# A change to a kernel

A Trainium2 kernel in Tile. Each change is traced through the code before it is run; then its result is given, and at the end why.

## The inputs

From the reference program:

~~~python
D_MODEL = 1024
BATCH = 1
SEQ = 2048
DEPTH = 2
GRID_W = 64
CTX_LEN = 256
EPS = 1e-6
POOL_GROUPS = 4
POOL_WINDOWS = (2, 4, 8, 16)
POOL_WIDTH = D_MODEL // 4
POOL_GROUP_DIM = POOL_WIDTH // POOL_GROUPS
HEAD_DIM = 128
N_Q_HEADS = (D_MODEL - POOL_WIDTH) // HEAD_DIM
N_KV_HEADS = 2
ATT_WIDTH = N_Q_HEADS * HEAD_DIM
KV_WIDTH = N_KV_HEADS * HEAD_DIM
Q_BLOCK = 128
ROPE_THETA = 10000.0
ROPE_FREQS = HEAD_DIM // 4
EVEN_SPLITS = (POOL_WIDTH, 2 * POOL_WIDTH, 2 * POOL_WIDTH + ATT_WIDTH,
               2 * POOL_WIDTH + ATT_WIDTH + KV_WIDTH, 2 * POOL_WIDTH + ATT_WIDTH + 2 * KV_WIDTH)
EVEN_IN = 2 * POOL_WIDTH + 2 * ATT_WIDTH + 2 * KV_WIDTH
EVEN_MIX = POOL_WIDTH + ATT_WIDTH
HY_ORDER = 2
HY_WIDTH = 3 * D_MODEL // 4
HY_EMB = 33
HY_BANDS = (HY_EMB - 1) // 2
HY_HIDDEN = 64
HY_DECAY_TARGET = 1e-2
HY_FAST_DECAY = 0.3
HY_SLOW_DECAY = 1.5
FN_WIDTH = D_MODEL - HY_WIDTH
ODD_IN = (HY_ORDER + 2) * HY_WIDTH + 2 * FN_WIDTH
ODD_MIX = HY_WIDTH + FN_WIDTH
~~~

The reference program's inputs, by name, type and shape:

~~~text
x: float32 [1, 2048, 1024]
c: float32 [1, 1024]
ctx: float32 [1, 256, 1024]
c_ctx: float32 [1024]
w_mod: float32 [2, 1024, 3072]
b_mod: float32 [2, 3072]
norm_g: float32 [2, 1024]
ev_w_in: float32 [1, 1024, 2560]
ev_w_out: float32 [1, 1024, 1024]
pool_w: float32 [1, 4, 64, 64]
pool_scale: float32 [1, 256]
q_norm_g: float32 [1, 128]
k_norm_g: float32 [1, 128]
od_w_in: float32 [1, 1024, 3584]
od_w_out: float32 [1, 1024, 1024]
hy_conv_w: float32 [1, 3, 2304]
hy_conv_b: float32 [1, 2304]
hy_w1: float32 [1, 33, 64]
hy_b1: float32 [1, 64]
hy_w2: float32 [1, 64, 64]
hy_b2: float32 [1, 64]
hy_w3: float32 [1, 64, 3072]
hy_freq: float32 [1, 64]
hy_skip: float32 [1, 2, 768]
fn_w: float32 [1, 256, 256]
final_g: float32 [1024]
~~~

## The kernel

This version passes the check below. Parts that the changes do not touch are left out, as marked.

~~~python
import heapq
import math
from contextlib import ExitStack
import numpy as np
import concourse.bass as bass
import concourse.tile as tile
from concourse import mybir
from concourse._compat import with_exitstack
from concourse.masks import make_identity
F32 = mybir.dt.float32
F32R = mybir.dt.float32r
AF = mybir.ActivationFunctionType
# ... lines 13 to 16 left out
P = 128
D = 1024
KD = D // P
L = 2048
CTX = 256
NB = L // 512
EPS = 1e-6
HD = 128
# ... lines 25 to 28 left out
SCALE = HD ** -0.5
EV_IN = 2560
OD_IN = 3584
HW_ = 768
NCH = HW_ // P
# ... lines 34 to 39 stand in the diff
    "S2 S1 S4 T0 D S3 p S0 M T1 V3 E1 F E0 V4 E3 E4 N T2 T3 E2 Z T4",
    "T0 S0 S1 S3 T1 S2 T2 S4 M V0 E0 V1 E1 E3 F T3 V2 E2 E4 Z T4",
]
PK1 = {"c": 0, "c_ctx": 8, "b0": 16, "b1": 40, "g0": 64, "g1": 72, "ps": 80}
PK2 = {"cw": 0, "cb": 54, "skip": 72, "fr": 84}
PK = (PK1, PK2, PK1)
# ... lines 46 to 48 left out
def constants():
# ... lines 50 to 62 left out
    n2 = np.arange(N2, dtype=f64)
# ... lines 64 to 88 left out
    edge = np.ones((2, P, 16))
    for gi, win in enumerate(WINDOWS):
# ... lines 91 to 98 left out
    for gi, win in enumerate(WINDOWS):
# ... lines 100 to 106 left out
def fft16(v, X, T, inv, s=None):
    C = X.shape[3]
    R, I = (16, 0) if inv else (0, 16)
# ... lines 110 to 112 left out
    def at(A, start, *dims):
        a = A if isinstance(A, bass.AP) else A[:]
        return bass.AP(a.tensor, a.offset + start * C, [a.ap[0]] + [[x * C, n] for x, n in dims] + [[1, C]])
    ops = []
    def put(dst, fn):
        ops.append((fn, 0.07 + 1.05e-3 * math.prod(dst.shape[1:])))
# ... lines 119 to 132 left out
    add, sub = ALU.add, ALU.subtract
# ... lines 134 to 194 left out
def tile_net(ctx, tc, i, k, out, keep=None):
    nc = tc.nc
    v, s, g, pe, sy = nc.vector, nc.scalar, nc.gpsimd, nc.tensor, nc.sync
    keep = {} if keep is None else keep
    def pool(stack, name, bufs=1, space=None, **kw):
        if space is not None:
            kw["space"] = space
        return stack.enter_context(tc.tile_pool(name=name, bufs=bufs, **kw))
    def mv(dst, src, eng=None):
        (eng or sy).dma_start(dst.bitcast(F32) if dst.dtype == F32R else dst, src.bitcast(F32) if src.dtype == F32R else src)
    dr = pool(ctx, "dr", 1, DRAM)
    def dram(name, shape, dt=F32):
        t = dr.tile(list(shape), dt, name=name)
        keep[name] = t
        return t
    qT = [[dram(f"qT{h}{x}", (P, L)) for x in "hl"] for h in range(NH)]
    kTd = [[dram(f"kT{h}{x}", (P, NKEY)) for x in "hl"] for h in range(NKV)]
    vd = [dram(f"v{x}", (NKEY, NKV * HD)) for x in "hl"]
    sg0 = [dram(f"sg0_{m}", (P, L)) for m in range(8)]
    av = [dram(f"av{m}", (P, L)) for m in range(2)]
    y0d = dram("y0", (KD, P, L))
    x1d = dram("x1", (L, D))
    h1T = [[dram(f"h1T{b}_{m}", (P, 2, 512)) for m in range(KD)] for b in range(NB)]
    ud = [dram(f"u{m}", (P, L)) for m in range(18)]
    sg1 = [dram(f"sg1_{m}", (P, L)) for m in range(8)]
    fid = [dram(f"fi{m}", (P, L)) for m in range(2)]
    y1d = [dram(f"y1{x}", (len(kks), P, L)) for x, kks in (("e", EARLY), ("l", LATE))]
    def y1_part(kk):
        n, kks = (0, EARLY) if kk in EARLY else (1, LATE)
        return y1d[n][kks.index(kk)]
# ... lines 225 to 230 stand in the diff
    cp = pool(ctx, "cp")
    ident = cp.tile([P, P], F32, name="ident")
    make_identity(nc, ident)
    ones = cp.tile([P, P], F32, name="ones")
    g.memset(ones, 1.0)
    col1 = cp.tile([P, P], F32, name="col1")
    col2 = cp.tile([P, P], F32, name="col2")
# ... lines 238 to 241 left out
    def split_to(src, hi, lo, hi_eng, lo_eng):
        if hi_eng is s:
            s.copy(hi, src)
        else:
            hi_eng.tensor_copy(hi, src)
        lo_eng.tensor_sub(lo, src, hi.bitcast(F32))
    def mm3(acc, ah, al, bh, bl, first, last):
        pe.matmul(acc, ah, bh, start=first, stop=False)
        pe.matmul(acc, ah, bl, start=False, stop=False)
        pe.matmul(acc, al, bh, start=False, stop=last)
    class Event:
        t = None
    class Lane:
        def __init__(self):
            self.todo, self.free, self.ready, self.wait = [], 0.0, 0.0, None
        def add(self, gen):
            self.todo.append(gen)
        def took(self, now, us):
            self.free = max(self.free, now) + us
        def upto(self, now, t):
            any_ = False
            while self.todo:
# ... lines 264 to 271 left out
                if got is None:
                    self.todo.pop(0)
                elif isinstance(got, Event):
                    self.wait = got
                else:
                    self.took(now, got[0])
                    self.ready = self.free + got[1]
            return any_
    class Jobs:
# ... lines 281 to 283 left out
        def lane(self):
            self.lanes.append(Lane())
            return self.lanes[-1]
        def at(self, t, us, fn):
            heapq.heappush(self.later, (t, self.n, us, fn))
            self.n += 1
        def store(self, dst, src):
            self.late.append((dst, src))
# ... lines 292 to 294 left out
        def pump(self):
            more = True
            while more:
                more = False
                if self.later and self.later[0][0] <= self.now:
# ... lines 300 to 302 left out
                    more = True
# ... lines 304 to 309 left out
        def until(self, done):
            self.pump()
            while not done():
                times = [self.later[0][0]] if self.later else []
                for ln in self.lanes:
                    if ln.todo and (ln.wait is None or ln.wait.t is not None):
                        w = ln.ready if ln.wait is None else max(ln.ready, ln.wait.t)
                        times.append(max(ln.free, w) - self.ahead)
                self.flush()
                self.now = max(self.now, min(times))
                self.pump()
# ... lines 321 to 323 left out
    def load_wout(sp, wp, w, kks, dst, gb, wait=4.0, eng=sy, ve=v):
# ... lines 325 to 329 left out
        for x, kk in enumerate(kks):
# ... lines 331 to 333 left out
            raw = raws.pop(x)
            ve.tensor_mul(raw, raw, gb)
            wh = wp.tile([P, D], F32R, tag=f"woh{kk}", name=f"woh{kk}")
            wl = wp.tile([P, D], F32R, tag=f"wol{kk}", name=f"wol{kk}")
            s.copy(wh, raw)
            yield 1.2, 3.0
            ve.tensor_sub(wl, raw, wh.bitcast(F32))
            dst[kk] = wh, wl
            yield 1.2, 0.0
    def load_gate(wp, n):
        gb = wp.tile([P, D], F32, tag="gate", name=f"gate{n}", bufs=1)
        sy.dma_start(gb, gated[n].rearrange("(o a) b -> o (a b)", o=1).to_broadcast([P, D]))
        return gb
    def rstd_steps(sp, ss, n, tag, scale):
        var = sp.tile([P, n], F32, tag=tag + "va", name=tag + "va")
        v.tensor_scalar(out=var, in0=ss, scalar1=scale, scalar2=EPS, op0=ALU.mult, op1=ALU.add)
# ... lines 350 to 356 left out
        v.tensor_scalar(out=sd, in0=sd, scalar1=-0.5, scalar2=1.5, op0=ALU.mult, op1=ALU.add)
        v.tensor_mul(r, r, sd)
        yield r
    def normed_steps(sp, xs):
        nt = len(xs)
        ss = sp.tile([P, nt], F32, tag="ss", name="ss")
        for t in range(nt):
            jk = sp.tile([P, D], F32, tag="jk", name="jk", bufs=1)
            s.activation(jk, xs[t], AF.Square, accum_out=ss[:, t : t + 1])
        yield 0.0, 1.0 * nt
        for r in rstd_steps(sp, ss, nt, "n", 1.0 / D):
            if type(r) is tuple:
                yield r
        for t in range(nt):
            v.tensor_scalar(out=xs[t], in0=xs[t], scalar1=r[:, t : t + 1], scalar2=None, op0=ALU.mult)
        yield 0.7 * nt + 0.6, 0.5
    def modulated_steps(sp, pp, xs, gs, sh, emit, lo_eng):
        nt = len(xs)
        w = nt * P
        for m in range(KD):
            pt = pp.tile([P, 512], F32, tag="tp", name="tp")
            for t in range(nt):
                pe.transpose(pt[:, t * P : (t + 1) * P], xs[t][:, m * P : (m + 1) * P], ident)
            hf = sp.tile([P, 512], F32, tag="hf", name="hf")
            s.activation(hf[:, :w], pt[:, :w], AF.Identity, bias=sh[:, m : m + 1], scale=gs[:, m : m + 1])
# ... lines 382 to 394 stand in the diff
        eng.dma_start(raw, bass.AP(w.tensor, w.offset + kk * P * OD_IN + m0 * P, [[OD_IN, P], [(m1 - m0) * P, 2], [1, P]]))
    with ExitStack() as st, tc.manual_schedule(engines=EVERY):
        sp = pool(st, "a_sb", 2)
        wp = pool(st, "a_w", 16)
        pm = pool(st, "a_ps", 4, PSUM)
# ... lines 400 to 404 left out
        def load_tb(tb):
            if tb % 2 == 0:
                xt = sp.tile([P, 4, D], F32, tag="xt", name="xt", bufs=1)
# ... lines 408 to 418 left out
        def weights(c0, dst):
            raws = []
            for kk in range(KD + 4):
                if kk < KD:
                    raw = wp.tile([P, 256], F32, tag="raw", name="raw", bufs=6)
                    sy.dma_start(raw, i["ev_w_in"][0, kk * P : (kk + 1) * P, c0 : c0 + 256])
                    raws.append(raw)
                if kk > 3:
                    wh = wp.tile([P, 256], F32R, tag="wh", name="wh")
                    wl = wp.tile([P, 256], F32R, tag="wl", name="wl")
                    split_to(raws.pop(0), wh, wl, s, g)
                    dst.append((wh, wl))
                    yield 0.8, 0.0
        def norm_parts(xs):
            ss = sp.tile([P, 4], F32, tag="ss", name="ss")
            for t in range(4):
                jk = sp.tile([P, D], F32, tag="jk", name="jk", bufs=1)
                s.activation(jk, xs[t], AF.Square, accum_out=ss[:, t : t + 1])
                yield
            for r in rstd_steps(sp, ss, 4, "n", 1.0 / D):
                yield
            for t in range(4):
                v.tensor_scalar(out=xs[t], in0=xs[t], scalar1=r[:, t : t + 1], scalar2=None, op0=ALU.mult)
                if t == 1:
                    yield
        with ExitStack() as s2:
# ... lines 445 to 461 left out
            w1 = hc_.tile([66, P], F32, name="hw1")
            w2 = hc_.tile([P, P], F32, name="hw2")
# ... lines 464 to 472 left out
            for n, name in enumerate(("hy_freq", "hy_b1", "hy_b2")):
                src = i[name]
# ... lines 475 to 511 left out
                acc = pm.tile([P, 512], F32, tag="acc", name="macc")
# ... lines 513 to 540 left out
            def hidden(src, w):
                accs = []
                for b in range(2):
                    accs.append(pm.tile([P, 512], F32, tag="acc", name="facc"))
# ... lines 545 to 589 left out
            for half in range(2):
                h4 = hd2[half * 64 : half * 64 + 64].rearrange("p (a b) -> p a b", a=8)
                up, dn = slice(4 * half, 4 * half + 4), slice(4 - 4 * half, 8 - 4 * half)
# ... lines 593 to 600 left out
        hp = pool(st, "a_h", 18)
        class Aside:
            def __init__(self):
                self.todo, self.free, self.ready = [], 0.0, 0.0
            def add(self, gen):
                self.todo.append(gen)
# ... lines 607 to 616 left out
            def until(self, gen=None):
                while self.todo if gen is None else gen in self.todo:
                    self.step()
        now = [0.0]
# ... lines 621 to 625 left out
        def turn(xs, gs, sh, tiles, lo_eng=(v, v)):
# ... lines 627 to 690 left out
        def modulation():
# ... lines 692 to 698 left out
            def sums(blk):
                ac = acs.pop(blk)
                for e in range(2):
                    at = 2 * blk + e
                    pe.matmul(mc[:, at : at + 1], ac[:, e * P : (e + 1) * P], ones[:, 0:1], start=True, stop=True)
# ... lines 704 to 736 left out
        def mixer():
            invw = sp.tile([P, 2], F32, name="invw", bufs=1)
            sy.dma_start(invw, k["invw"])
            for m in range(2):
# ... lines 741 to 746 left out
                src = av[m].rearrange("p (a b) -> p a b", a=N2)
# ... lines 748 to 752 left out
                for c in range(2):
# ... lines 754 to 766 left out
                    w0, w1 = WINDOWS[2 * m], WINDOWS[2 * m + 1]
                    lo_s, hi_s = 8 - w1 // 2, 24 + w1 // 2
                    wid, cur = 1, u
                    while wid < w1:
                        hi_s -= wid
                        pr = slice(0, P) if wid < w0 else slice(64, P)
                        mid = (lo_s + hi_s) // 2
# ... lines 774 to 789 left out
                        acc = pm.tile([P, 512], F32, tag="acc", name="pacc")
                        pe.matmul(acc, bd, u[:, 8 + 8 * b : 16 + 8 * b, :].rearrange("p a b -> p (a b)"), start=True, stop=True)
                        y = sp.tile([P, 512], F32, tag="ev", name="py", bufs=3)
                        v.scalar_tensor_tensor(out=y.rearrange("p (a b) -> p a b", a=8), in0=acc.rearrange("p (a b) -> p a b", a=8), scalar=col1[:, PK1["ps"] + m : PK1["ps"] + m + 1],
                                               in1=sg[:, 8 * b : 8 * b + 8, c0 : c0 + 64],
                                               op0=ALU.mult, op1=ALU.mult)
# ... lines 796 to 799 left out
            acc = pm.tile([P, 512], F32, tag="acc", name="acc")
# ... lines 801 to 804 left out
        def cols(hT, w, m):
            acc = pm.tile([P, 512], F32, tag="acc", name="acc")
            cl = slice(m * P, (m + 1) * P)
# ... lines 808 to 810 left out
        def heads_part(hT, w, nt, tb, nm, dst, col0, accs=None):
# ... lines 812 to 816 left out
            for t in range(nt):
                acc = accs[t] if accs else rows(hT, w, t)
                s.copy(raw[:, t].rearrange("p h d -> p (h d)"), acc[:, :256])
                for h in range(2):
                    jk = sp.tile([P, HD], F32, tag="qjk", name="qjk", bufs=1)
# ... lines 822 to 827 left out
        def v_part(hT, w, nt, key0, accs=None):
# ... lines 829 to 838 left out
        def c_part(hT, w, mts, tb):
            for m, (kind, n) in enumerate(mts):
                acc = cols(hT, w, m)
                ev = sp.tile([P, 512], F32, tag="ev", name="ev", bufs=3)
# ... lines 843 to 871 left out
        accs = [pm.tile([P, 512], F32, tag="acc", name="acc") for _ in range(4)]
# ... lines 873 to 957 left out
        sp = pool(st, "f_u", 1, side="right")
# ... lines 959 to 1054 left out
        acc = pm.tile([P, 512], F32, tag="acc", name="oacc")
# ... lines 1056 to 1058 left out
    with ExitStack() as st:
        ptp = pool(st, "b_pt", 6)
        vp = pool(st, "b_v", 1)
        sp = pool(st, "b_sb", 2)
# ... lines 1063 to 1069 left out
        def load_k(kv):
# ... lines 1071 to 1073 left out
            for c in range(5):
                cl = slice(c * 512, c * 512 + span(c))
# ... lines 1076 to 1106 left out
        def scores(B, c):
# ... lines 1108 to 1112 left out
            cl = slice(c * 512, c * 512 + n)
# ... lines 1114 to 1163 left out
        def store():
            while stores:
                mv(*stores.pop())
# ... lines 1167 to 1238 left out
        with tc.manual_schedule(engines=EVERY):
# ... lines 1240 to 1252 left out
            before = None
            for n in range(len(blocks)):
# ... lines 1255 to 1258 left out
                for what in BLOCK[odd + 2 * len(ready)].split():
# ... lines 1260 to 1262 left out
                    elif x == "p":
                        next(prep, None)
                    elif x == "T":
                        turned(cur, c)
                    elif x == "V" and (odd and c < 3 or before):
                        values(key if odd and c < 3 else before, c)
                    elif x == "D" and before:
                        diagonals(before)
                    elif x == "N" and before:
                        finish(before)
                    elif nxt and x in "SMEZ":
                        if x == "S":
                            scores(nxt, c)
                        elif x == "M":
                            highest(nxt)
                        elif x == "E":
# ... lines 1279 to 1283 left out
                if odd:
                    before = key
                else:
                    if n == len(blocks) // 2:
                        load_v(1)
                    store()
                    prefetch(n + 4)
            values(before, 3)
            values(before, 4)
            diagonals(before)
            finish(before)
            store()
            while queue:
                fill()
    def squares(sp, pj, xs, tag="tp"):
        nt = len(xs)
        s2 = sp.tile([P, nt, 2], F32, tag="s2", name="s2")
        for t in range(nt):
            for x in range(2):
                jk = pj.tile([P, 512], F32, tag=tag, name="jk")
                s.activation(jk, xs[t][:, x * 512 : (x + 1) * 512], AF.Square, accum_out=s2[:, t, x : x + 1])
        yield 0.0, 1.3 * nt
        ss = sp.tile([P, nt], F32, tag="ss", name="ss")
        v.tensor_reduce(out=ss, in_=s2, axis=AX.X, op=ALU.add)
        for r in rstd_steps(sp, ss, nt, "n", 1.0 / D):
            if type(r) is tuple:
# ... lines 1310 to 1324 stand in the diff
    hts1 = {}
    def load_h(x):
        if x < len(STEPS):
            _, tb, kk = STEPS[x]
            y = x // GS * GS * 2 - 1 - x
            if x >= GS and x % GS <= HL:
# ... lines 1331 to 1336 left out
    def load_w(x):
        if x < len(STEPS) and x % GS < KD:
            gi, _, kk = STEPS[x]
            w = wts[gi, kk] = d_w.tile([P, 2, 4, P], F32R, tag="w", name="dw")
            mv(w.rearrange("p x a b -> p (x a b)"), wid[gi][kk].rearrange("p x a -> p (x a)"))
    with ExitStack() as st, tc.manual_schedule(engines=EVERY):
        sp = pool(st, "c_sb", 2)
        hp = pool(st, "c_h", 8)
        wp = pool(st, "c_w", 1)
        ep = pool(st, "c_e", 3)
# ... lines 1347 to 1351 left out
        jobs = Jobs()
        dve, ctl = jobs.lane(), jobs.lane()
        def load_xs(tb, x):
            x2 = sp.tile([P, 2, D], F32, tag="xt", name="cxt", bufs=4)
# ... lines 1356 to 1358 left out
        def split_y(t):
            if t < 16:
                src = ys.pop(t)
                y = yps[1].tile([P, 2, KD, P], F32R, tag="y", name="y2")
                s.copy(y[:, 0], src)
                v.tensor_sub(y[:, 1], src, y[:, 0].bitcast(F32))
                dve.took(jobs.now, 1.1)
# ... lines 1366 to 1371 left out
        def first_weights():
            for n, mt in enumerate(FIRST):
                for x in range(2):
                    kl = slice(4 * x, 4 * x + 4)
                    raw = ep.tile([P, 4, P], F32, tag="ev", name="craw")
                    sy.dma_start(raw, i["od_w_in"][0, x * 512 : (x + 1) * 512, mt * P : (mt + 1) * P].rearrange("(k p) c -> p k c", p=P))
# ... lines 1378 to 1380 left out
                if n == 0:
                    xs[1] = [load_xs(1, x) for x in range(2)]
        hts, free, turned_ = {}, {-1: Event()}, {}
        free[-1].t = 0.0
        def turn_one(tb, m):
# ... lines 1386 to 1392 stand in the diff
            dve.took(jobs.now, 1.1)
            hts[tb].append((h[:, 0], h[:, 1]))
            jobs.store(h1T[tb][m], h)
            if m < KD - 1:
                jobs.at(jobs.now + 1.6, 0.43, lambda: turn_one(tb, m + 1))
            else:
                turned_[tb].t = jobs.now + 1.5
                if tb + 2 < NB:
                    xs[tb + 2] = [load_xs(tb + 2, x) for x in range(2)]
        def norm(tb):
# ... lines 1403 to 1406 left out
            for t in range(4):
                v.tensor_scalar(out=slabs[t], in0=slabs[t], scalar1=r[:, t : t + 1], scalar2=None, op0=ALU.mult)
# ... lines 1409 to 1411 left out
        def project0(tb):
            accs = [pp.tile([P, 512], F32, tag=f"acc{n}", name=f"cacc{n}") for n in range(4)]
            for ns in ((0, 1, 2, 3),) if tb < NB - 1 else ((0,), (1,), (2,), (3,)):
                for kk in range(KD):
                    jobs.until(lambda: turned_[tb].t is not None or len(hts[tb]) > kk + C_EARLY)
                    hi, lo = hts[tb][kk]
                    for n in ns:
                        mm3(accs[n], ws[n][0][:, kk, :], ws[n][1][:, kk, :], hi, lo, kk == 0, kk == KD - 1)
                    if kk < KD - 1:
                        jobs.pe(0.65 * len(ns))
# ... lines 1422 to 1434 stand in the diff
            u = per.tile([P, N2, P], F32, tag="u", name="u0")
            z = per.tile([P, N2, P], F32, tag="ct", name="z0")
            X = per.tile([P, 2, N2, P], F32, tag="B", name="X0")
            u0.append(u)
            Xs[0] = X
            w0, w1, w2, wb = (col2[:, x : x + 1] for x in (0, 18, 36, PK2["cb"]))
            for tb in range(2):
                yield columns[tb]
                sy.dma_start(u[:, 4 * tb : 4 * tb + 4, :], ud[0][:, tb * 512 : (tb + 1) * 512].rearrange("p (a b) -> p a b", a=4))
            yield 0.0, FIRST_Z
            def turn(slots):
# ... lines 1446 to 1448 left out
                zT = sp.tile([P, 4, P], F32, tag="zT", name="czT")
                s.copy(zT[:, : len(slots)], pt[:, : len(slots)])
                jobs.at(jobs.now + 1.3, 0.44 * len(slots), lambda: mm(slots, zT))
            def mm(slots, zT):
                for x in range(0, len(slots), 2):
                    acc = pm.tile([P, 2, 2, P], F32, tag="acc", name="ca")
                    for q in range(2):
                        for r in range(2):
                            pe.matmul(acc[:, r, q, :], dft[:, slots[x + q], r, :], zT[:, x + q, :], start=True, stop=True)
                    to = slice(slots[x], slots[x] + 2) if slots[x] < 15 else slice(15, None, -15)
                    s.copy(X[:, :, to, :], acc)
            def add(dst, src, w):
                v.scalar_tensor_tensor(out=dst, in0=src, scalar=w, in1=dst, op0=ALU.mult, op1=ALU.add)
            for tb, a, b, sets in ((1, 1, 7, ((1, 2, 3, 4), (5, 6))), (2, 7, 11, ((7, 8, 9, 10),)),
                                   (3, 11, 16, ((11, 12, 13, 14), (15, 0)))):
                yield columns[tb]
                s.activation(z[:, a:b], u[:, a:b], AF.Identity, bias=wb, scale=w1)
                if tb == 3:
                    s.activation(z[:, 0], u[:, 0], AF.Identity, bias=wb, scale=w1)
                yield 0.0, 0.5 + 0.12 * (b - a)
                add(z[:, a:b], u[:, a - 1 : b - 1], w0)
                if tb < 3:
                    add(z[:, a:b], u[:, a + 1 : b + 1], w2)
                else:
                    add(z[:, a : b - 1], u[:, a + 1 : b], w2)
                    add(z[:, 15, : P - 1], u[:, 0, 1:], w2)
                    add(z[:, 0, 1:], u[:, 15, : P - 1], w0)
                    add(z[:, 0], u[:, 1], w2)
# ... lines 1477 to 1486 left out
        tiles = {}
# ... lines 1488 to 1502 left out
        for tb in range(NB):
# ... lines 1504 to 1518 left out
            if tb == NB - 1:
                woside.close()
                per = pool(tables, "e_c", 1, side="right")
# ... lines 1522 to 1526 left out
                jobs.lane().add(next_weights())
            if tb:
                project0(tb - 1)
        for x in range(HL):
            load_h(x)
        project0(NB - 1)
        jobs.finish()
        for mt in FIRST:
            udone[mt].t = 0.0
    QK, QU = (g, sy, s)[QSEL % 3], (g, sy, s)[QSEL // 3]
    with ExitStack() as st, tc.manual_schedule(engines=EVERY):
        bp = pool(st, "e_b", 2)
        sp = pool(st, "e_sb", 2)
        ct = pool(st, "e_ct", 3)
        it = pool(st, "e_it", 1)
        idft = it.tile([P, N2, 2, P], F32, name="idft")
        took = [1]
        def third():
            took[0] += 1
            return (bp if (took[0] - 1) % 3 else per).tile([P, 2, N2, P], F32, tag="B", name=f"gB{took[0]}")
        p1 = pool(st, "e_p1", 2, PSUM)
        jobs = Jobs(AHEAD, SLOW)
        dve, ctl = jobs.lane(), jobs.lane()
# ... lines 1550 to 1562 left out
        cdone = {mt: Event() for mt in convs}
# ... lines 1564 to 1568 left out
                room[6 * (o + 1) + j] = gdone[n - 3] if before_[1] else s1done[units.index((before_[0], 1))]
                if o == 0:
                    room[j] = gdone[n - 3] if before_[1] else s1done[n - 2]
        cout, lastz, final = {}, [], Event()
        def conv(n):
# ... lines 1574 to 1602 stand in the diff
            g.dma_start(idft, k["idft"])
            yield 0.0, 0.0
        def s1(n):
            if n > 1:
                yield s4done[n - 2]
            yield zready[n]
            X = Xs[n] = third()
            z = zs.pop(n)
            zT = {}
            def turn(b):
                pt = p1.tile([P, 4, P], F32, tag="to", name="gt_")
                for q in range(4):
                    pe.transpose(pt[:, q, :], z[:, 4 * b + q, :], ident)
                zT[b] = sp.tile([P, 4, P], F32, tag="zT", name="zT")
                s.copy(zT[b], pt)
                jobs.at(jobs.now + 1.3, 1.75, lambda: mm(b))
            def mm(b):
# ... lines 1620 to 1622 left out
                for h in range(2):
                    acc = p1.tile([P, 2, 2, P], F32, tag="a", name="ga")
                    for q in range(2):
                        for r in range(2):
                            pe.matmul(acc[:, r, q, :], dft[:, 4 * b + 2 * h + q, r, :], zT[b][:, 2 * h + q, :], start=True, stop=True)
                    s.copy(X[:, :, 4 * b + 2 * h : 4 * b + 2 * h + 2, :], acc)
# ... lines 1629 to 1631 left out
        def s4(n):
            j, o = units[n]
            idx = o * NCH + j
            mt = 6 * (o + 1) + j
            yield cdone[mt]
            T, z = Ts.pop(n), cout.pop(mt)
            if o:
# ... lines 1639 to 1641 left out
                sg = per.tile([P, N2, P], F32, tag="ct", name="gsg")
                QK.dma_start(sg, sg1[j].rearrange("p (a b) -> p a b", a=N2))
                yield 0.0, 5.0
            def part(b):
                acc = p1.tile([P, 4, P], F32, tag="to", name="go")
# ... lines 1647 to 1649 left out
                jobs.at(jobs.now + (LAG if b else LAG0), 0.0, lambda: gated(b, acc))
# ... lines 1651 to 1678 left out
        def take_z(n):
            mt = units[n][0]
            yield cdone[mt]
            zs[n] = cout.pop(mt)
            zready[n].t = jobs.now
        def conv_units():
            for n, (j, o) in enumerate(units):
                yield s1done[n]
                X = Xs.pop(n)
                T = Ts[n] = third()
                Ks = {}
                def load_K(b):
                    Ks[b] = sp.tile([P, 2, 4, P], F32, tag="K", name="gK", bufs=4)
# ... lines 1692 to 1697 left out
                for b in range(4):
                    sl = slice(4 * b, 4 * b + 4)
# ... lines 1700 to 1712 left out
        s1lane, s4lane = jobs.lane(), jobs.lane()
# ... lines 1714 to 1719 left out
            if units[n][1] == 0:
                s1lane.add(take_z(n))
            s1lane.add(s1(n))
        dve.add(conv_units())
        os_, hs = ExitStack(), ExitStack()
# ... lines 1725 to 1731 stand in the diff
                    load_w(x + W_LOAD)
                if x % KD == 0:
                    accs = [pm.tile([P, 512], F32, tag=f"acc{n}", name=f"dacc{n}") for n in range(4)]
                hi, lo = hts1[x]
                w = wts[gi, kk]
                for n, acc in enumerate(accs):
                    mm3(acc, w[:, 0, n, :], w[:, 1, n, :], hi, lo, x % KD == 0, x % KD == KD - 1)
                load_h(x + HL)
                if x == len(STEPS) - 40:
                    for n in range(2):
                        sy.dma_start(M[n], fnd[:, n])
                if x == len(STEPS) - 1:
                    first_w.close()
                    gp = pool(hs, "h_g", 1, side="right")
                    fs_ = [gp.tile([P, N2, P], F32, tag="f", name="f")]
# ... lines 1747 to 1759 stand in the diff
        wo, raws, ys = {}, {}, {}
        def load_weights(n, w):
            mv(w, wod[n])
            wo[n] = w[:, 0], w[:, 1]
        def load_early(t):
            if t < SPLIT:
# ... lines 1766 to 1768 left out
        def terms(t):
            return EARLY[: NF if t < FEW else NE] if t < SPLIT else ()
        wx = pool(os_, "o_x", 1)
        with ExitStack() as fs:
# ... lines 1773 to 1779 left out
            fs_.append(wx.tile([P, N2, P], F32, tag="w", name="f1"))
            col, ncol, mid, f1k, altc = (modc[:, 2 * n : 2 * n + 2].unsqueeze(2) for n in range(5))
            altc = altc[:, 0]
            G = gp.tile([P, 2, 2, N2, 64], F32, tag="G", name="G")
            def fold(a, f):
                s.copy(G[:, 0, a, 0, 0:1], f[:, 0, 0:1])
                s.mul(G[:, 1, a, 0, 0:1], f[:, 0, 0:1], 0.0)
# ... lines 1787 to 1789 left out
                s.copy(f1k[:, a, :], f[:, 0, 64:65])
                dve.took(jobs.now, 2.5)
            sy.dma_start(fs_[1], fid[1].rearrange("p (a b) -> p a b", a=N2))
            sy.dma_start(altc, k["alt"][0:P].rearrange("(p o) -> p o", o=1))
            jobs.pe(FOLD)
            fold(0, fs_[0])
            jobs.pe(FOLD1)
            fold(1, fs_[1])
            gates = []
            def load_gates(e):
                sg = gp.tile([P, N2, P], F32, tag="f", name="hsg")
                sy.dma_start(sg, sg1[6 + e].rearrange("p (a b) -> p a b", a=N2))
# ... lines 1802 to 1813 left out
            for t0 in range(0, 8, 4):
                accs = [bank() for _ in range(4)]
# ... lines 1816 to 1838 left out
            for lb in range(2):
# ... lines 1840 to 1854 left out
                def sums(e):
                    Es = sp.tile([P, 4, P], F32, tag="zT", name="Es").rearrange("p a b -> p (a b)")
                    for x, b in enumerate((col, ncol)):
                        s.activation(Es.rearrange("p (a x b) -> p x a b", a=4, x=2)[:, x], EO[e][0].rearrange("p (a x b) -> p x a b", a=4, x=2)[:, x],
                                     AF.Identity, bias=b[:, e], scale=1.0)
                    jobs.at(jobs.now + HALF, 0.0, lambda: halves_of(e, Es))
# ... lines 1861 to 1890 left out
        with os_:
# ... lines 1892 to 1904 left out
                xt = sp.tile([P, 4, P], F32, tag="zT", name="ox").rearrange("p a b -> p (a b)")
# ... lines 1906 to 1912 left out
            def first_pass(t, wp):
                y = ys.pop(t)
                for nh in range(2):
# ... lines 1916 to 1919 left out
                    jobs.at(jobs.now + (ADDED if t >= FEW else ADDF), 0.0, lambda acc=acc, nh=nh: added(acc, t, nh))
            late_w = []
            def more_weights():
                if not late_w and all(ydone[6 + e].t is not None for e in range(2)):
# ... lines 1924 to 1926 left out
                    for kk in EARLY[NF:]:
                        late_w.append(wp.tile([P, 2, D], F32R, name=f"w{kk}"))
                        load_weights(kk, late_w[-1])
            with ExitStack() as ls:
# ... lines 1931 to 1933 left out
                accs = [(pm.tile([P, 512], F32, tag="acc", name="oacc"), t, nh) for t in range(2) for nh in range(2)]
                for kk in EARLY[:NF]:
                    for acc, t, nh in accs:
                        nl = slice(nh * 512, nh * 512 + 512)
# ... lines 1938 to 1940 left out
                for acc, t, nh in accs:
                    added(acc, t, nh)
                for t in range(2, FEW):
                    more_weights()
                    first_pass(t, yp if t + 1 < FEW else None)
            jobs.until(lambda: all(ydone[6 + e].t is not None for e in range(2)))
            more_weights()
            lp, yp = pool(os_, "o_l", 2), pool(os_, "o_y", 2)
            split_early(FEW, yp)
            def late_weights():
# ... lines 1951 to 1953 left out
                W = per.tile([P, 2, 2, D], F32R, tag="B", name="wo2")
                load_weights(LATE[0], W[:, 0])
                load_weights(LATE[1], W[:, 1])
                load_weights(LATE[2], ct.tile([P, 2, D], F32R, tag="ct", name="wo3"))
            wlane.add(late_weights())
            for t in range(FEW, SPLIT):
                first_pass(t, yp)
# ... lines 1961 to 1969 stand in the diff
            xs = {}
            def load_last(t):
                if t < 16:
                    if t % 4 == 0:
                        xs[t // 4] = bp.tile([P, 4, D], F32, tag="B", name="ixt")
                    sy.dma_start(xs[t // 4][:, t % 4], x1d[t * P : (t + 1) * P, :])
                    raw = raws[t] = sp.tile([P, 2, 4, P], F32, tag="K", name="oyk", bufs=4).rearrange("p a b c -> p (a b) c")
                    tl = slice(t * P, (t + 1) * P)
# ... lines 1978 to 1981 left out
            def split_last(t):
                if t < 16:
                    jobs.until(lambda: len(lastz) > t // 4)
                    raw = raws.pop(t)
                    y = lp.tile([P, 2, NL + 1, P], F32R, tag="y1", name="oy1")
                    for to, src in ((slice(NL), raw[:, :NL]), (NL, lastz[0][:, t])):
                        s.copy(y[:, 0, to], src)
                        v.tensor_sub(y[:, 1, to], src, y[:, 0, to].bitcast(F32))
                    dve.took(jobs.now, 0.7)
                    ys[t] = {kk: (y[:, 0, x], y[:, 1, x]) for x, kk in enumerate(LATE)}
                    more = EARLY[len(terms(t)) :]
                    if more:
                        ys[t].update(zip(more, planes(raw[:, NL : NL + len(more)], len(more), f"y{NE}", yp)))
            def last(t, xrow, ss, cuts):
                var, sd, r = (sp.tile([P, 1], F32, tag="n" + x, name="n" + x) for x in ("va", "sd", "r"))
                if len(cuts) > 1:
                    s.activation(ss[:, 0:1], ss[:, 0:1], AF.Identity, bias=ss[:, 1:2], scale=1.0)
                s.activation(sd, ss[:, 0:1], AF.Sqrt, bias=eps, scale=1.0 / D)
                e = (v, g)[LASTE]
                yield 0.0, LASTW
                e.tensor_scalar(out=var, in0=ss[:, 0:1], scalar1=1.0 / D, scalar2=EPS, op0=ALU.mult, op1=ALU.add)
                v.reciprocal(r, sd)
                e.tensor_scalar(out=sd, in0=r, scalar1=r, scalar2=var, op0=ALU.mult, op1=ALU.mult)
                e.scalar_tensor_tensor(out=r, in0=sd, scalar=3.0, in1=r, op0=ALU.subtract, op1=ALU.mult)
                yield 0.0, LASTR
                for c in cuts:
                    v.scalar_tensor_tensor(out=xrow[:, c], in0=xrow[:, c], scalar=r, in1=fg[:, c], op0=ALU.mult, op1=ALU.mult)
                    jobs.store(outr[:, t, c], xrow[:, c])
                yield 1.2, 0.0
            sums_ = {}
            def summed(acc, xrow, t, nh):
                c = slice(nh * 512, (nh + 1) * 512)
                v.tensor_add(xrow[:, c], acc, xrow[:, c])
                dve.took(jobs.now, 0.6)
                cuts = [slice(0, 512), slice(512, D)] if t == 15 else [slice(0, D)]
# ... lines 2017 to 2058 left out
~~~

## The check

Each version is built for the chip and then run in the instruction-level simulator with its race detector on. The run must end, and the outputs must be finite and agree with the reference within bounds. A version can fail by a data race, a semaphore race, a deadlock, NaN or inf, wrong values, a read of memory that it has not written, or a refusal by the build. The simulator fills memory that was never written with NaN and refuses most reads of bytes that still belong to an earlier tile. Tile gives a tile its slot at its first write; tiles of one tag take their slots in the order in which the code first writes them, while other ready work may be reordered; a deadlock over slots is found when the kernel is built.

## Change 1, to the kernel above

~~~diff
--- before.py
+++ after.py
@@ -34,6 +34,7 @@
 N2 = 16
 WINDOWS = (2, 4, 8, 16)
 EARLY, LATE = (0, 1, 2, 6, 7), (3, 4, 5)
+FIRST = (0, 1, 6, 7)
 BLOCK = [
     "T0 p S0 S1 F S2 S3 S4 M T1 f p F D V3 V4 E1 N E3 T2 E0 T3 p E4 E2 F T4 Z",
     "T0 S0 S1 T1 S2 S3 p S4 M p F V0 E3 E0 T2 V1 E1 p F T3 T4 E2 V2 E4 Z",
@@ -225,6 +226,7 @@
     specd = [[dram(f"spec{j}_{o}", (P, 2, N2, P)) for o in range(2)] for j in range(NCH)]
     wid = [[dram(f"wi{gi}_{kk}", (P, 2, 512)) for kk in range(KD)] for gi in range(6)]
     wevd, wod = ([dram(f"w{x}{kk}", (P, 2, D)) for kk in range(KD)] for x in "eo")
+    firstd = [dram(f"first{mt}", (P, P)) for mt in range(18)]
     hdd = dram("hdd", (8, 64, 4, P))
     fnd = dram("fn", (P, 2, 2, 256))
     gated = [dram(f"gate{n}", (KD, P)) for n in range(2)]
@@ -382,13 +384,12 @@
             hi, lo = emit(m)
             split_to(hf[:, :w], hi[:, :w], lo[:, :w], v, lo_eng[m % 2])
             yield 1.3, 0.0
-    LASTE, LASTR, GATE2, FOLD1, HALF, SUM0, SUM1, ADDF, FEW, LASTW, IN_C, FFT_N, FFT_LATE, HL, DR, DE, EW0, EW1, SPLIT, SUMMED, QSEL, CV0, CV1, CV2, CV3, COL, NW0, NW1, FIRST_Z, MORE, X0_SQ, X0_STEP, TRAIL, C_EARLY, A_TURN, A_SLOW, A_AHEAD, A_W, A_PACE, LAG0, FOLD, WAIT, AHEAD, LAG, APART, LOW, W_LOAD, W_HIGH, W_LOW, ADDED, SLOW = 0, 0.5, 5, 6, 1.5, 0.2, 1.5, 3, 9, 3.5, 25, 6, 4, 3, 4, 4, 8.0, 2.5, 15, 0.5, 1, 14, 12, 8, 15, 5, 24, 0, 20.0, 8, [7, 7, 11, 11], (0, 0, 0, 0, 2, 2, 2, 2), 11, 1, 2.5, 0.25, 3.5, 4, 1.05, 7, 2, 6.0, 2.5, 5, 5, 2, 6, 6, 4, 8, 1.02
+    LASTE, LASTR, GATE2, FOLD1, HALF, SUM0, SUM1, ADDF, FEW, LASTW, IN_C, FFT_N, FFT_LATE, HL, DR, DE, EW0, EW1, SPLIT, SUMMED, QSEL, CV0, CV1, CV2, CV3, CV_N, CV_S, DE_, COL, NW0, NW1, FIRST_Z, MORE, X0_SQ, X0_STEP, TRAIL, C_EARLY, A_TURN, A_SLOW, A_AHEAD, A_W, A_PACE, LAG0, FOLD, WAIT, AHEAD, LAG, APART, LOW, W_LOAD, W_HIGH, W_LOW, ADDED, SLOW = 0, 0.5, 5, 6, 1.5, 0.2, 1.5, 3, 9, 3.5, 25, 6, 4, 3, 4, 4, 8.0, 2.5, 15, 0.5, 1, 0.3, 2.5, 6, 10, 5, 1.7, 5, 5, 24, 0, 20.0, 8, [7, 7, 11, 11], (0, 0, 0, 0, 2, 2, 2, 2), 11, 1, 2.5, 0.25, 3.5, 4, 1.05, 7, 2, 6.0, 2.5, 5, 5, 2, 6, 6, 4, 8, 1.02
     xr = i["x"][0].rearrange("(p b) d -> p b d", b=N2)
     outr = out[0].rearrange("(p b) d -> p b d", b=N2)
     ET = mybir.EngineType
     EVERY = {ET.PE, ET.DVE, ET.Activation, ET.Pool, ET.SP}
-    FIRST = (0, 1, 6, 7)
-    MGROUPS = [(2, 8, 12, 18), (3, 9, 13, 19), (4, 10, 14, 20), (5, 11, 15, 21), (24, 25, 26, 27), (16, 22, 17, 23)]
+    MGROUPS = [(2, 8, 12, 18), (3, 9, 13, 19), (4, 10, 14, 20), (5, 11, 15, 21), (16, 22, 24, 25), (17, 23, 26, 27)]
     def load_columns(raw, gi, kk, half, eng=sy):
         m0, m1 = MGROUPS[gi][2 * half : 2 * half + 2]
         w = i["od_w_in"]
@@ -1310,15 +1311,64 @@
                 yield r
         yield r
     udone = {mt: Event() for mt in range(28)}
-    def keep_cols(jobs, ep, mt, acc, tb):
+    edges = {}
+    def taps(mt):
+        return *(col2[:, 18 * x + mt : 18 * x + mt + 1] for x in range(3)), ud[mt].rearrange("p (a b) -> p a b", a=N2)
+    def add_to(dst, src):
+        g.dma_start(dst, src, accum_op=ALU.add)
+    def keep_cols(jobs, ep, mt, acc, tb, up=True):
         bl = slice(tb * 512, (tb + 1) * 512)
         ev = ep.tile([P, 512], F32, tag="ev", name="dev")
-        if mt < 18 or mt in (24, 25):
+        if 0 < mt < 18:
+            s.copy(ev, acc)
+            convlane[0].add(short_conv(jobs, ep, mt, ev.rearrange("p (a b) -> p a b", a=4), tb, up))
+        elif mt < 18 or mt in (24, 25):
             s.copy(ev, acc)
             jobs.store((ud[mt] if mt < 18 else fid[mt - 24])[:, bl], ev)
         else:
             s.activation(ev, acc, AF.Silu)
             jobs.store(sg1[mt - 18 if mt < 24 else mt - 20][:, bl], ev)
+    def short_conv(jobs, ep, mt, u, tb, up):
+        w0, w1, w2, o = taps(mt)
+        n0 = 4 * tb
+        first, final_ = (0, NB - 1) if up else (NB - 1, 0)
+        wn, wf = (w0, w2) if up else (w2, w0)
+        next_, other = (3, 0) if up else (0, 3)
+        own, of = (slice(1, 4), slice(0, 3)) if up else (slice(0, 3), slice(1, 4))
+        yield 0.0, CV0
+        mid = ep.tile([P, 4, P], F32, tag="ev", name="dm")
+        s.activation(mid, u, AF.Identity, bias=col2[:, PK2["cb"] + mt : PK2["cb"] + mt + 1], scale=w1)
+        far = nextfar()
+        s.mul(far, u, wf)
+        yield 0.0, CV_S
+        v.scalar_tensor_tensor(out=mid[:, own], in0=u[:, of], scalar=wn, in1=mid[:, own], op0=ALU.mult, op1=ALU.add)
+        if tb == first:
+            edges[mt] = ep.tile([P, P], F32, tag="eb", name="deb", bufs=4)
+        else:
+            v.tensor_add(mid[:, other], mid[:, other], edges[mt])
+        s.mul(edges[mt], u[:, next_], wn)
+        jobs.lanes[0].took(jobs.now, 0.8)
+        def put():
+            sy.dma_start(o[:, n0 : n0 + 4], mid)
+            if tb == first:
+                sy.dma_start(firstd[mt], far[:, other])
+        def more():
+            x = int(tb == first)
+            if up:
+                add_to(o[:, n0 - 1 + x : n0 + 3], far[:, x:])
+            else:
+                add_to(o[:, n0 + 1 : n0 + 5 - x], far[:, : 4 - x])
+            if tb == final_:
+                to0, to15 = (edges[mt], firstd[mt]) if up else (firstd[mt], edges[mt])
+                add_to(o[:, 0, 1:], to0[:, : P - 1])
+                add_to(o[:, 15, : P - 1], to15[:, 1:])
+                del edges[mt]
+        jobs.at(jobs.now + CV1, 0.0, put)
+        jobs.at(jobs.now + CV2, 0.0, more)
+    fars, convlane = [], []
+    def nextfar():
+        fars.append(fars.pop(0))
+        return fars[-1]
     STEPS = [(gi, tb, kk) for gi in range(len(MGROUPS)) for tb in range(NB)[:: 1 - gi % 2 * 2] for kk in range(KD)[:: 1 - gi % 2 * 2]]
     GS = NB * KD
     tables, first_w = ExitStack(), ExitStack()
@@ -1386,7 +1436,7 @@
             pt = pt_.tile([P, 512], F32, tag="tp", name="tp")
             for t in range(4):
                 pe.transpose(pt[:, t * P : (t + 1) * P], xs[tb][t // 2][:, t % 2, m * P : (m + 1) * P], ident)
-            hf = sp.tile([P, 512], F32, tag="hf", name="hf", bufs=1)
+            hf = sp.tile([P, 4, P], F32, tag="zT", name="hf").rearrange("p a b -> p (a b)")
             s.activation(hf, pt, AF.Identity, bias=mod[1][:, m : m + 1], scale=gsc[1][:, m : m + 1])
             h = hp.tile([P, 2, 512], F32R, tag="h", name="ch")
             split_to(hf, h[:, 0], h[:, 1], v, v)
@@ -1422,13 +1472,43 @@
                 for n in ns:
                     if n == 0 and tb > 1:
                         s.copy(u0[0][:, 4 * tb : 4 * tb + 4, :], accs[n].rearrange("p (a b) -> p a b", a=4))
+                    elif n == 0:
+                        keep_cols(jobs, ep, 0, accs[n], tb)
                     else:
-                        keep_cols(jobs, ep, FIRST[n], accs[n], tb)
+                        first_conv(n, FIRST[n], accs[n].rearrange("p (a b) -> p a b", a=4), tb)
                 if 0 in ns:
                     columns[tb].t = jobs.now + 0.65 * len(ns) + COL
                 if 3 in ns:
                     free.setdefault(tb, Event()).t = jobs.now
                 jobs.pe(0.65 * len(ns))
+        before = {}
+        def first_conv(n, mt, u, tb):
+            w0, w1, w2, o = taps(mt)
+            n0 = 4 * tb
+            mid = ep.tile([P, 4, P], F32, tag="ev", name="cm")
+            s.activation(mid, u, AF.Identity, bias=col2[:, PK2["cb"] + mt : PK2["cb"] + mt + 1], scale=w1)
+            low = ep.tile([P, P], F32, tag="cl", name="cl", bufs=3)
+            s.mul(low, u[:, 0], w2)
+            def rest():
+                for to, of, w in ((slice(1, 4), slice(0, 3), w0), (slice(0, 3), slice(1, 4), w2)):
+                    v.scalar_tensor_tensor(out=mid[:, to], in0=u[:, of], scalar=w, in1=mid[:, to], op0=ALU.mult, op1=ALU.add)
+                if tb:
+                    v.tensor_add(mid[:, 0], mid[:, 0], before[n])
+                else:
+                    before[n] = ep.tile([P, P], F32, tag=f"cb{n}", name="cb", bufs=1)
+                s.mul(before[n], u[:, 3], w0)
+                dve.took(jobs.now, 1.4)
+                jobs.store(o[:, n0 : n0 + 4], mid)
+                if tb == 0:
+                    jobs.store(firstd[mt], low)
+                jobs.at(jobs.now + 4.0, 0.0, edge)
+            def edge():
+                if tb:
+                    add_to(o[:, n0 - 1], low)
+                if tb == NB - 1:
+                    add_to(o[:, 0, 1:], before[n][:, : P - 1])
+                    add_to(o[:, 15, : P - 1], firstd[mt][:, 1:])
+            jobs.at(jobs.now + 1.3, 0.0, rest)
         columns = [Event() for _ in range(NB)]
         u0 = []
         def first_unit():
@@ -1574,29 +1654,10 @@
             mt = convs[n]
             yield udone[mt]
             yield cdone[convs[n - 1]]
-            u = per.tile([P, N2, P], F32, tag="u", name="cu")
-            QU.dma_start(u, ud[mt].rearrange("p (a b) -> p a b", a=N2))
-            yield 0.0, CV0
             if mt in room:
                 yield room[mt]
             o = cout[mt] = (per if mt < 6 else ct).tile([P, N2, P], F32, tag="ct", name="co")
-            s.activation(o, u, AF.Identity, bias=col2[:, PK2["cb"] + mt : PK2["cb"] + mt + 1],
-                         scale=col2[:, 18 + mt : 19 + mt])
-            yield 0.0, 2.2
-            for a in (0, 8):
-                t = sp.tile([P, 8, P], F32, tag="tap", name="tap", bufs=1)
-                s.mul(t, u[:, a : a + 8], col2[:, mt : mt + 1])
-                yield 0.0, 1.2
-                if a == 0:
-                    g.dma_start(o[:, 1:9], t, accum_op=ALU.add)
-                    yield 0.0, CV1
-                else:
-                    g.dma_start(o[:, 9:], t[:, :7], accum_op=ALU.add)
-                    g.dma_start(o[:, 0, 1:], t[:, 7, : P - 1], accum_op=ALU.add)
-            s.mul(u, u, col2[:, 36 + mt : 37 + mt])
-            yield 0.0, CV2
-            g.dma_start(o[:, :15], u[:, 1:], accum_op=ALU.add)
-            g.dma_start(o[:, 15, : P - 1], u[:, 0, 1:], accum_op=ALU.add)
+            QU.dma_start(o, ud[mt].rearrange("p (a b) -> p a b", a=N2))
             yield 0.0, CV3
             cdone[mt].t = jobs.now
         def load_idft():
@@ -1725,7 +1786,10 @@
         mp = pool(os_, "o_m", 2)
         M = [mp.tile([P, 2, 256], F32, tag="m", name=f"M{x}") for x in range(2)]
         with ExitStack() as ps:
-            ep = pool(ps, "d_e", DE)
+            ep = pool(ps, "d_e", DE_)
+            u8 = per.tile([P, N2, P], F32, tag="u", name="far")
+            convlane.append(jobs.lane())
+            fars.extend(u8[:, 4 * x : 4 * x + 4] for x in range(4))
             pm = pool(ps, "d_ps", 1, PSUM)
             for x, (gi, tb, kk) in enumerate(STEPS):
                 if x + W_LOAD >= KD:
@@ -1747,13 +1811,14 @@
                     sy.dma_start(fs_[0], fid[0].rearrange("p (a b) -> p a b", a=N2))
                 if x % KD == KD - 1:
                     for mt, acc in zip(MGROUPS[gi], accs):
-                        keep_cols(jobs, ep, mt, acc, tb)
+                        keep_cols(jobs, ep, mt, acc, tb, gi % 2 == 0)
                 jobs.pe(2.6)
-                if x % GS == 0 and x:
+                if x % GS == CV_N and x > GS:
                     for mt in MGROUPS[gi - 1]:
                         udone[mt].t = jobs.now
             jobs.pe(0.5)
             jobs.pe(0.5)
+            jobs.until(lambda: not edges)
             for mt in MGROUPS[-1]:
                 udone[mt].t = jobs.now
         NF, NE = 3, len(EARLY)
@@ -1961,9 +2026,9 @@
             jobs.pe(ADDED)
             jobs.until(lambda: final.t is not None and all(kk in wo for kk in LATE) and ydone[LATE[-2]].t is not None)
             jobs.flush()
-            fg = sp.tile([P, D], F32, tag="tap", name="fg", bufs=1)
+            jf = per.tile([P, 2, D], F32, tag="u", name="jk")
+            junk, fg = jf[:, 0], jf[:, 1]
             sy.dma_start(fg, i["final_g"].rearrange("(o d) -> o d", o=1).to_broadcast([P, D]))
-            junk = per.tile([P, D], F32, tag="u", name="jk")
             eps = modc[:, 12:13]
             g.memset(eps, EPS)
             s.mul(fg, fg, -0.5)
~~~

### Trace

1. The hunks in order.
- `FIRST` moves up to module level.
- DRAM tiles `firstd[mt]`, [P, P], are added.
- The constants gain `CV_N, CV_S, DE_`. `MGROUPS[4]` and `MGROUPS[5]` are regrouped.
- `keep_cols` sends 0 < mt < 18 to the new `short_conv`, which uses `edges` (tag "eb", 4 slots), `fars` and `convlane`.
- `turn_one` takes `hf` from tag "zT".
- `project0` calls `first_conv` (tags "ev", "cl", "cb{n}"), which keeps the PSUM accumulator for a later job.
- `conv` becomes a single load of `ud[mt]`.
- `ep` gets `DE_` slots and `u8` takes tag "u" of `per`.
- `udone` moves to `x % GS == CV_N`, and an `until(not edges)` is added.
- `fg` and `junk` share one tile of tag "u".

2. Constants, matched from QSEL: QSEL 1, CV0 0.3, CV1 2.5, CV2 6, CV3 10, CV_N 5, CV_S 1.7, DE_ 5, COL 5, NW0 24, NW1 0, FIRST_Z 20.0. Before QSEL nothing moved. The rest lines up.

3. MGROUPS. `load_columns` uses a stride of (m1-m0)*P: (16,22) gives 6, (24,25) gives 1, (17,23) gives 6 and (26,27) gives 1. All 24 non-FIRST columns still appear once. `fid[0]` is read at the last step, and its group 4 finished 32 steps earlier.

4. Arithmetic of `short_conv`. The position is b*16+a, so slot 0 takes its left neighbour from slot 15 at b-1. The removed code did this with `o[:, 0, 1:]` and `t[:, 7, : P - 1]`.
- Up, tb=0: mid[1:4] += w0*u[0:3]; `far` = w2*u; `o[:, 0:3]` += far[1:]; firstd = w2*u[0]; edges = w0*u[3].
- Up, tb=1: mid[0] += edges; `o[:, 3:7]` += far.
- Up, tb=3: `o[:, 11:15]` += far; to0 = edges = w0*u15; to15 = firstd = w2*u0.
- Down, tb=3: mid[0:3] += w2*u[1:4]; `o[:, 13:16]` += w0*u[12:15]; firstd = w0*u15; edges = w2*u[12].
- Down, tb=0: mid[3] += edges; `o[:, 1:5]` += far; to0 = firstd; to15 = edges = w2*u0.
Every term occurs once. The tap columns `18 * x + mt` equal the old mt, 18+mt and 36+mt. The direction `gi % 2 == 0` matches the tb order in `STEPS`.

5. Does an add reach `o` before the block's plain store? `put` is set at +2.5 and `more` at +6 from one instant, so the store is traced first. The Trainium skill's DMA page says that two DMAs on one queue are unordered and that accumulates lose updates without a semaphore wait. Here both touch the same DRAM tile `ud[mt]`, whose overlapping accesses are tracked, so the completion waits are generated.

6. Is `far` overwritten before its `more` is traced? There are four quarters, and at most three convs per tb. A fourth conv starts 8*2.6 = 20.8 later; the last `more` falls near 3*2.0+6 = 12. The old quarter's readers are already traced.

7. Slots of "ev" in section d. Four `ev` are written and mid0 takes the fifth slot. mid1 can take the slot of ev0, whose last reader is `s.mul(edges[mt], u[:, next_], wn)`. The lane runs conv 0 to its end before conv 1, so that reader precedes mid1 on the ACT queue. mid2 follows in the same way from ev1. The next tb starts after the `put`s. No cycle.

8. "eb" has 4 slots. A group has three live edges. The next group's second edge waits for a `more` traced earlier on the Pool queue. It closes.

9. `udone` at x=37 for group 0. The last `keep_cols` is at x=31, and seven `jobs.pe(2.6)` (18.2) lie between, against about 12 for `more`. x=5 is excluded by `x > GS`. The last group is covered by `jobs.until(lambda: not edges)`: edges[17] exists from tb=3 of its down pass until its final `more`, so `min(times)` always has an entry. `ep` therefore closes after all uses.

10. `first_conv` arithmetic. w0 and w2 go inside the block, `before[n]` feeds mid[0], `low` goes to o[n0-1], and the wraps use before = w0*u15 and firstd = w2*u0. These are correct. `before[n]` is read by the add before `s.mul` rewrites it.

11. "ev" has 3 slots in section c, but at tb=0 there are four tiles: ev for mt 0 and three mids, all before `jobs.pe`. Does mid3 block for ever? It waits on ACT for a slot. The oldest one's last reader is its SP store, issued at the flush, which needs only the ACT copy already done. Independently, mid1's `rest` has an `s.mul` behind mid3 on ACT, but mid3 does not depend on that `s.mul`. ACT resumes after the store. At tb=2 only three mids are live, and earlier ones have been stored.

12. The PSUM accumulator is now read by `rest` at +1.3. The next `project0` rewrites it after `jobs.pe(2.6)`, so the readers are traced before. ACT and DVE both read one bank; PSUM pages call that a collision, but bank tracking serialises the pair. Each DVE instruction has one PSUM input. ACT reads PSUM and writes SBUF. Legal.

13. `edge` runs at +4.0 after `rest` and, at tb=3, adds to slot 15, whose store was deferred by `jobs.store`. The clock must advance for `edge` to run. `until` shows `self.flush()` before the advance; the bodies of `pe` and `finish` are left out. The three "cl" slots are held about 5.3, while n=1 at tb=3 comes at least 10 after tb=2.

14. `hf` in "zT" with two slots, shared with `czT`. `hf` is freed by DVE at once and `czT` by matmuls at +1.3; successive `turn_one` calls are at least 1.6 apart. A cycle would need PE work up to that `mm` that depends on this very h or on other ACT work behind `hf`. `project0` can run beside the `turn_one` calls of its own tb, but it takes `hts[tb][kk]` only once `len(hts[tb]) > kk + C_EARLY` or all of that tb are turned. The remaining spacing sits in omitted lines, and no cycle shows.

15. `conv`. The removed `u`, `tap` and adds leave one load. The room wait stays ahead of the tile. `ud[0]` was never fully stored even before, so it is not a conv input. `u8` takes tag "u" after u0's readers, and `jf` takes it after the last `more`; [P,2,D] is 8 KiB, the same as [P,16,128]. Space: "ev" +2 KiB and "eb" +2 KiB against "tap" -4 KiB; section c has -2 KiB for hf and +3 KiB.

16. Weighing. No certain fault shows. The riskiest access is the accumulate into `ud[mt]` slot 15 and the following whole-row load. It is closed by the order of `put` before `more`, by `jobs.until(lambda: not edges)` and by tile dependencies. The residual risk lies in the omitted `flush` and `pe` bodies and in the shared "zT" slots. The forecast is a pass.

Verdict before the run: it passes the check (chance of passing: 80 in 100).

### Result

The version passed the check. It also gave the right result on a Trainium2 chip.

## Why change 1 passed

A near version deadlocked:

~~~text
DeadlockException: Deadlock detected!
Tile y0_22743 (needed by I-22744, InstDMACopy from kernel.py::1051) is waiting for a slot of tag 'y' of pool 'c_ya' (bufs=2); all of that tag's slots are held by y0_22392, y0_22470.
Tile cl_22725 (needed by I-22726, InstActivation from kernel.py::1491) is waiting for a slot of tag 'cl' (without tag= or offset=, a tile's tag is its name) of pool 'c_e' (bufs=2); all of that tag's slots are held by cl_22717, cl_22721.
If the tiles on a line above must be live at the same time, raise bufs= for their tag or give some of them another tag.
  line 2119, in kernel: with tile.TileContext(nc, schedule_with_timeline_sim=True) as tc:
~~~

From that version to this one (the hunks that bear on the fault; 6 others are left out):

~~~diff
--- before.py
+++ after.py
@@ -1488,5 +1488,5 @@
             mid = ep.tile([P, 4, P], F32, tag="ev", name="cm")
             s.activation(mid, u, AF.Identity, bias=col2[:, PK2["cb"] + mt : PK2["cb"] + mt + 1], scale=w1)
-            low = ep.tile([P, P], F32, tag="cl", name="cl", bufs=2)
+            low = ep.tile([P, P], F32, tag="cl", name="cl", bufs=3)
             s.mul(low, u[:, 0], w2)
             def rest():
~~~

The easiest place to break is `first_conv`. For tb 0 to 2, `project0` emits n = 1, 2 and 3 in one go, so three `low` tiles are written by `s.mul(low, u[:, 0], w2)` on ACT before any job runs. Their readers are issued later: the `firstd` store at tb 0, otherwise `add_to(o[:, n0 - 1], low)` in `edge`. `tag="cl", name="cl", bufs=3` gives each a slot, so ACT does not wait for a "cl" slot that another tile of the same trip holds.

The near version had `bufs=2`. Its message shows `cl_22725`, needed by an InstActivation, waiting for a slot while `cl_22717` and `cl_22721` hold both slots: the third tile of one trip. It also shows a `y0` DMA waiting for a 'y' slot of 'c_ya'. The likely cycle: the third write stops ACT, whose later work is needed to release a 'y' slot; the `y0` load stops its queue, and a store needed before a `cl` can be released stands behind it. The message does not name the instructions that close the cycle. The rule comes from the message: tiles that must be live together need as many slots. The six other differing hunks are not printed, so nothing can be said of them here.

The trace in hindsight. The forecast was right. Step 13 came closest: it counted three "cl" slots and a hold of 1.3 + 4.0 = 5.3, but tested only the gap between tb 2 and tb 3. It did not ask whether the three writes of one trip could share fewer slots, which is the near version's fault. Step 8 is false in "A group has three live edges": groups 4 and 5 hold one convolution each, 16 and 17. Step 11 tested the wait of the third mid on "ev" but not what may stand ahead of the store on SP, and it named only tb 0, though tb 1 also writes four "ev" tiles, since `n == 0` goes to `keep_cols` there too. Steps 13 and 14 rested on left-out lines. The result settles the doubts about `flush` and `pe`, the "zT" slots and the accumulates into `ud[mt]`; the chip run also gave the right result.

To carry over. When a job writes several tiles of one tag on an in-order engine and their readers are issued later, count the tiles written in one trip against `bufs`, and check what else stands ahead of those readers on their queues.
